# A change to a kernel

A Trainium2 kernel in Tile for eight cores. Each change is traced through the code before it is run; then its result is given, and at the end why.

## The inputs

From the reference program:

~~~python
D_MODEL = 1024
BATCH = 1
SEQ = 512
DEPTH = 1
CHUNK = 64
N_MEM = 256
HEAD_DIM = 64
FOX_HEADS = 8
CHUNK_HEADS = 8
FOX_WIDTH = FOX_HEADS * HEAD_DIM
CHUNK_WIDTH = CHUNK_HEADS * HEAD_DIM
IN_COLS = 3 * FOX_WIDTH + FOX_HEADS + 3 * CHUNK_WIDTH
Q_BLOCK = 128
LEFT_CHUNKS = 8
REL_CLIP = 128
NUM_REL = CHUNK + REL_CLIP
MEM_HEADS = 4
MEM_HEAD_DIM = D_MODEL // MEM_HEADS
D_FF = -(-8 * D_MODEL // 768) * 256
EPS = 1e-6
NEG_INF = -1e30
kernel_name = "hybrid_fox_chunkrel_memxattn_block"
_drawn_inputs = setup_float32
def setup_float32(seed: int = 0) -> dict:
    key = jax.random.key(0)
    ks = jax.random.split(key, 24)
    def nrm(k, shape, scale):
        return scale * jax.random.normal(k, shape, jnp.float32)
    def gain(k, n):
        return 1.0 + nrm(k, (DEPTH, n), 0.05)
    s_d = D_MODEL ** -0.5
    w_in = jnp.concatenate([
        nrm(ks[0], (DEPTH, D_MODEL, 3 * FOX_WIDTH), s_d),
        nrm(ks[1], (DEPTH, D_MODEL, FOX_HEADS), 0.1 * s_d),
        nrm(ks[2], (DEPTH, D_MODEL, 3 * CHUNK_WIDTH), s_d),
    ], axis=-1)
    b_fgate = jnp.linspace(3.0, 7.0, FOX_HEADS)[None, :] + nrm(ks[3], (DEPTH, FOX_HEADS), 0.3)
    return {
        "x": jax.random.normal(ks[4], (BATCH, SEQ, D_MODEL), jnp.float32),
        "mem": jax.random.normal(ks[5], (BATCH, N_MEM, D_MODEL), jnp.float32),
        "g_mix_pre": gain(ks[6], D_MODEL),
        "w_in": w_in,
        "b_fgate": b_fgate,
        "rel_bias": nrm(ks[7], (DEPTH, CHUNK_HEADS, NUM_REL), 0.5),
        "g_fox_out": gain(ks[8], FOX_WIDTH),
        "g_chunk_out": gain(ks[9], CHUNK_WIDTH),
        "w_out": nrm(ks[10], (DEPTH, D_MODEL, D_MODEL), s_d),
        "g_mix_post": gain(ks[11], D_MODEL),
        "g_mem_pre": gain(ks[12], D_MODEL),
        "g_mem_kv": gain(ks[13], D_MODEL),
        "w_mem_q": nrm(ks[14], (DEPTH, D_MODEL, D_MODEL), s_d),
        "w_mem_kv": nrm(ks[15], (DEPTH, D_MODEL, 2 * D_MODEL), s_d),
        "w_mem_o": nrm(ks[16], (DEPTH, D_MODEL, D_MODEL), s_d),
        "g_mem_post": gain(ks[17], D_MODEL),
        "g_ffn_pre": gain(ks[18], D_MODEL),
        "w_gate_up": nrm(ks[19], (DEPTH, D_MODEL, 2 * D_FF), s_d),
        "w_down": nrm(ks[20], (DEPTH, D_FF, D_MODEL), D_FF ** -0.5),
        "g_ffn_post": gain(ks[21], D_MODEL),
    }
def setup_float32(seed=0):
    import zlib
    import numpy as np
    out = dict(_drawn_inputs(seed))
    spreads = {}
    factors = {}
    for name, (base, spread) in spreads.items():
        noise = np.random.default_rng([zlib.crc32(name.encode()), seed]).standard_normal(out[name].shape)
        drawn = base * np.exp(spread * noise) if base else spread * noise
        out[name] = __import__('jax').numpy.asarray(drawn.astype(out[name].dtype))
    for name, factor in factors.items():
        out[name] = (out[name] * factor).astype(out[name].dtype)
    return out
def setup_inputs():
    return {k: jnp.asarray(v).astype(jnp.bfloat16) for k, v in setup_float32(0).items()}
~~~

## The kernel

This version passes the check below. Parts that the changes do not touch are left out, as marked.

~~~python
import concourse.bass as bass
from concourse import mybir
BF = mybir.dt.bfloat16
F32 = mybir.dt.float32
ACT = mybir.ActivationFunctionType
OP = mybir.AluOpType
AX = mybir.AxisListType
NEG = -1e30
EPS = 1e-6
GROUPS = [list(range(8))]
SYNC = mybir.DependencyInfo(mybir.DependencyClass.Sync, mybir.DependencyReason.DATA)
def input_shard_spec():
    return {
        "mem": (None, "hbm", None),
        "w_mem_q": (None, None, ("core_a", "core_b")),
        "w_mem_o": (None, ("core_a", "core_b"), None),
    }
def kernel(tc, ins, outs):
    nc = tc.nc
    out = outs[0]
    V, S, T, P, G = nc.vector, nc.scalar, nc.tensor, nc.sync, nc.gpsimd
    def after(dma, inst):
        tc.add_manual_dep(dma.ins, inst.ins.name, SYNC, reason="hold a bulk load back")
    with (
        tc.manual_schedule(),
        tc.tile_pool(name="w", bufs=1) as wp,
        tc.tile_pool(name="rot", bufs=2) as rp,
        tc.tile_pool(name="att", bufs=4) as tp8,
        tc.tile_pool(name="dram", bufs=1, space=bass.MemoryType.DRAM) as dp,
        tc.tile_pool(name="psS", bufs=4, space=bass.MemoryType.PSUM) as pS,
        tc.tile_pool(name="psM", bufs=3, space=bass.MemoryType.PSUM) as pM,
        tc.tile_pool(name="psW", bufs=1, space=bass.MemoryType.PSUM) as pW,
    ):
        pools = {"S": pS, "M": pM, "W": pW}
        def ps(tag="M", shape=(128, 512), dt=F32):
            return pools[tag].tile(list(shape), dt, tag="ps" + tag, name="ps" + tag)
        ecm = tc.tile_pool(name="early", bufs=1)
        ep = ecm.__enter__()
        ident = wp.tile([128, 128], BF, name="ident")
        V.memset(ident[:], 0.0)
        fk = wp.tile([128, 2], F32, name="fk")
        V.memset(fk[:, 0:1], 1.0)
        V.memset(fk[:, 1:2], 0.0)
        ones = wp.tile([128, 512], BF, name="ones")
        V.memset(ones[:], 1.0)
        jrev = wp.tile([128, 128], BF, name="jrev")
        V.memset(jrev[:], 0.0)
        triu = wp.tile([128, 128], BF, name="triu")
# ... lines 49 to 55 stand in the diff
            epsb[n] = wp.tile([128, 1], F32, name=f"eps{n}")
            V.memset(epsb[n][:], n * EPS)
        pair = wp.tile([128, 128], F32, name="pair")
        V.memset(pair[:], 0.0)
        mfl = wp.tile([128, 256], F32, name="mfl")
        V.memset(mfl[:], 0.0)
        nlf = wp.tile([128, 8, 2], BF, name="nlf")
        V.memset(nlf[:], 0.0)
        nlo = wp.tile([128, 8, 2], BF, name="nlo")
        V.memset(nlo[:], 0.0)
        hl = wp.tile([128, 4, 64], BF, name="hl")
        V.memset(hl[:], 0.0)
# ... lines 68 to 76 stand in the diff
        h0 = (gpid % 4) * 2
# ... lines 78 to 128 stand in the diff
        wk = ep.tile([128, 8, 256], BF, name="wk")
# ... lines 130 to 156 stand in the diff
        vpid = nc.vector.partition_id()
        flag = wp.tile([128, 1], F32, name="flag")
# ... lines 159 to 177 stand in the diff
        mT = ep.tile([128, 8, 128], BF, name="mT")
        wqT = ep.tile([128, 2, 1024], BF, name="wqT")
        kvT = ep.tile([128, 4, 128], BF, name="kvT")
        am = wp.tile([128, 8, 128], BF, name="am")
        bm = wp.tile([128, 1024], BF, name="bm")
        def mem_t():
            t = ps("M", (128, 1024), BF)
            for k in range(8):
                T.transpose(t[:, k * 128:k * 128 + 128], mems[:, k * 128:k * 128 + 128], ident[:])
            S.copy(mT[:].rearrange("p a b -> p (a b)"), t[:])
        def mem_wq(d):
            t = ps("M", (128, 1024), BF)
            for k in range(8):
                T.transpose(t[:, k * 128:k * 128 + 128], wq[:, k, d * 128:d * 128 + 128], ident[:])
            if d == 0:
                S.copy(wqT[:, d, :], t[:])
            else:
# ... lines 195 to 339 stand in the diff
            t = ps("M", (128, 1024), BF)
            for h in range(2):
# ... lines 342 to 362 stand in the diff
                kt = b * 4 + k
                for d in range(2):
                    T.matmul(t[:, k * 128:k * 128 + 128], lhsT=wqT[:, d, kt * 128:kt * 128 + 128], rhs=kvT[:, d, :], start=(d == 0), stop=(d == 1))
            V.tensor_tensor(out=am[:, b * 4:b * 4 + 4, :], in0=t[:].rearrange("p (a b) -> p a b", a=4),
                            in1=gm16[:, b * 4:b * 4 + 4].unsqueeze(2).to_broadcast([128, 4, 128]), op=OP.mult)
        def mem_b(n):
            t = ps("M")
# ... lines 370 to 415 stand in the diff
            return ap.rearrange("p (a b) -> p a b", a=8)
        def gb(g):
            return g.unsqueeze(2).to_broadcast([128, 8, 64])
        def rstd(src_sq, name, dt=F32):
            t = ps("M")
            for k in range(8):
                T.matmul(t[:, 0:64], lhsT=ones[:, 0:128], rhs=src_sq[:, k * 64:k * 64 + 64], start=(k == 0), stop=(k == 7))
            l = rp.tile([128, 64], F32, name="rstdl")
            S.activation(out=l[:], in_=t[:, 0:64], func=ACT.Ln, bias=epsb[1024][:])
            r = wp.tile([128, 64], dt, name=name)
            S.activation(out=r[:], in_=l[:], func=ACT.Exp, scale=-0.5)
            return r
        def rbb(r):
            return r[:].unsqueeze(1).to_broadcast([128, 8, 64])
        def proj64(w, rhs):
            t = ps("S")
            for c in range(8):
                for k in range(8):
                    T.matmul(t[:, c * 64:c * 64 + 64], lhsT=w[:, k, c * 128:c * 128 + 128], rhs=rhs(k), start=(k == 0), stop=(k == 7))
            return t
        def post(y, g, res, name, nwarm):
            sq = wp.tile([128, 512], BF, name="post_sq")
            S.activation(out=sq[:], in_=y[:], func=ACT.Square)
            yg = wp.tile([128, 512], BF, name="post_yg")
            V.tensor_tensor(out=r8(yg[:]), in0=r8(y[:]), in1=gb(g), op=OP.mult)
            r = rstd(sq, name + "r", BF)
            if nwarm:
                warm(sq[:, 0:128], nwarm)
            u = wp.tile([128, 512], BF, name="post_u")
            V.tensor_tensor(out=r8(u[:]), in0=r8(yg[:]), in1=rbb(r), op=OP.mult)
# ... lines 446 to 460 stand in the diff
            mem_a(0)
            mem_a(1)
            osq = wp.tile([128, 512], BF, name="post_sq")
            S.activation(out=osq[:], in_=of, func=ACT.Square)
# ... lines 465 to 471 stand in the diff
                T.matmul(t[:, (k // 4) * 64:(k // 4) * 64 + 64], lhsT=ones[:, 0:128], rhs=osq[:, k * 64:k * 64 + 64], start=(k % 4 == 0), stop=(k % 4 == 3))
            ro = wp.tile([128, 128], F32, name="ro")
            isqrt(ro[:], t[:, 0:128], 512)
            mem_kv(1)
            onr = rp.tile([128, 512], BF, name="tmpb")
            for b in range(2):
                V.tensor_tensor(out=onr[:, b * 256:b * 256 + 256].rearrange("p (a b) -> p a b", a=4), in0=og[:, b * 256:b * 256 + 256].rearrange("p (a b) -> p a b", a=4),
                                in1=ro[:, b * 64:b * 64 + 64].unsqueeze(1).to_broadcast([128, 4, 64]), op=OP.mult)
            mix = proj64(wout, lambda k: onr[:, k * 64:k * 64 + 64])
            x1 = post(mix, gpo, xTo, "p1", 0)
            mem_b(0)
            bcopy = mem_b(1)
            incb = cc.remote_dma_broadcast_einops(ball[:], bm[:], remote_sem=cc.sems[1], repeat="R p f -> S p R f")
            cc.wait_inc(cc.sems[0], inca, acquire=[aall[:]])
            cc.wait_inc(cc.sems[1], incb, acquire=[ball[:]])
        gpp = ps("M")
        for q in range(4):
            T.matmul(gpp[32 * q:32 * q + 32, 0:256], lhsT=ones[0:1, 0:32], rhs=gprow[:, 256 * q:256 * q + 256], start=True, stop=True, tile_position=(0, 32 * q))
        gpost = wp.tile([128, 256], BF, name="gpost")
        S.activation(out=gpost[:], in_=gpp[:, 0:256], func=ACT.Copy, scale=32.0)
        ecm.__exit__(None, None, None)
        lcm = tc.tile_pool(name="late", bufs=1, reuse_waits="tile")
# ... lines 494 to 497 left out
        wdr = ins["w_down"][0]
        hold = P.dma_start(out=wg[:], in_=wgu[:, :, bass.ds(pid * 352, 352)])
        after(hold, bcopy)
        P.dma_start(out=wu[:], in_=wgu[:, :, bass.ds(pid * 352 + 2816, 352)])
        P.dma_start(out=wd[:, 0:2, :], in_=wdr[bass.ds(pid * 352, 256), :].rearrange("(k p) c -> p k c", p=128))
        P.dma_start(out=wd[0:96, 2, :], in_=wdr[bass.ds(pid * 352 + 256, 96), :])
        gcomb = wp.tile([128, 8], F32, name="gcomb")
        G.tensor_tensor(out=gcomb[:], in0=gmpo, in1=gfpre, op=OP.mult)
        x1g = wp.tile([128, 512], BF, name="x1g")
        G.tensor_tensor(out=r8(x1g[:]), in0=r8(x1[:]), in1=gb(gfpre), op=OP.mult)
        x1q = wp.tile([128, 512], BF, name="post_sq")
        V.tensor_tensor(out=x1q[:], in0=x1[:], in1=x1[:], op=OP.mult)
        sc = ps("S")
        r2p = ps("M")
        def sc_mm(k):
            for h in range(2):
                T.matmul(sc[64 * h:64 * h + 64, :], lhsT=x1[:, k * 64:k * 64 + 64],
# ... lines 515 to 517 left out
        for k in range(8):
            for h in range(2):
                T.matmul(r2p[64 * h:64 * h + 64, 0:1], lhsT=x1q[:, k * 64:k * 64 + 64], rhs=ones[:, 0:1], start=(k == 0), stop=(k == 7))
        for k in range(4, 8):
            sc_mm(k)
        warm(x1q[:, 0:128], 7)
        r2 = wp.tile([128, 1], F32, name="r2")
        isqrt(r2[:], r2p[:, 0:1], 1024)
# ... lines 526 to 528 left out
        pe = rp.tile([128, 512], BF, name="tmpa")
        pn = rp.tile([128, 512], BF, name="tmpb")
        rzz = wp.tile([128, 2], F32, name="rzz")
        ptp = ps("M", (128, 1024), BF)
        pT = wp.tile([128, 4, 128], BF, name="pT")
        V.tensor_reduce(out=mx[:], in_=sc[:].rearrange("p (a b) -> p a b", a=2), axis=AX.X, op=OP.max, negate=True)
        V.tensor_scalar(out=nb[:], in0=mx[:], scalar1=r2[:], scalar2=None, op0=OP.mult)
        for a in range(2):
            cs = slice(a * 256, a * 256 + 256)
            S.activation(out=pe[:, cs], in_=sc[:, cs], func=ACT.Exp, scale=r2[:], bias=nb[:, a:a + 1], accum_out=zz[:, a:a + 1])
        for a in range(2):
# ... lines 540 to 542 left out
            for b in range(2 * a, 2 * a + 2):
                T.transpose(ptp[:, b * 128:b * 128 + 128], pn[:, b * 128:b * 128 + 128], ident[:])
            V.tensor_copy(pT[:, 2 * a:2 * a + 2, :].rearrange("p a b -> p (a b)"), ptp[:, cs])
            if a == 0:
                warm(pn[:, 0:128], 2)
        ca = ps("S")
        for a in range(2):
            for c in range(8):
                for b in (2 * a, 2 * a + 1):
                    for h in range(2):
                        T.matmul(ca[:, c * 64:c * 64 + 64], lhsT=ball[:, b + 4 * h, c * 128:c * 128 + 128], rhs=pT[:, b, 64 * h:64 * h + 64],
                                 start=(a == 0 and c == 0 and b == 0 and h == 0), stop=True, skip_group_check=True)
# ... lines 555 to 557 left out
        with tc.collective(replica_groups=GROUPS, shared_outs=[hA[:], hB[:], r3a[:]], sems=3) as cc:
            sq = wp.tile([128, 512], BF, name="post_sq")
            S.activation(out=sq[:], in_=ca[:], func=ACT.Square)
# ... lines 561 to 563 left out
            warm(sq[:, 0:128], 6)
            xg = rp.tile([128, 512], BF, name="tmpa")
            incs = []
            for b, dst in enumerate((hA, hB)):
                hs = slice(256 * b, 256 * b + 256)
                u = rp.tile([128, 256], BF, name="hu")
                V.tensor_tensor(out=u[:].rearrange("p (a b) -> p a b", a=4), in0=ygg[:, hs].rearrange("p (a b) -> p a b", a=4),
                                in1=rr[:].unsqueeze(1).to_broadcast([128, 4, 64]), op=OP.mult)
                V.tensor_tensor(out=xg[:, hs], in0=u[:], in1=x1g[:, hs], op=OP.add)
                incs.append(cc.remote_dma_broadcast_einops(dst[:], xg[:, hs], remote_sem=cc.sems[b], repeat="R p f -> S p R f"))
            yg = wp.tile([128, 512], BF, name="post_u")
            V.tensor_tensor(out=r8(yg[:]), in0=r8(ca[:]), in1=gb(gmpo), op=OP.mult)
            V.tensor_tensor(out=r8(yg[:]), in0=r8(yg[:]), in1=rbb(rr), op=OP.mult)
            x2 = wp.tile([128, 512], BF, name="p2x")
            V.tensor_tensor(out=x2[:], in0=yg[:], in1=x1[:], op=OP.add)
            x2q = wp.tile([128, 512], BF, name="post_sq")
            V.tensor_tensor(out=x2q[:], in0=x2[:], in1=x2[:], op=OP.mult)
            warm(xg[:, 0:128], 7)
            r3 = rstd(x2q, "r3")
            S.preload_act_table_set("silu_and_others")
            incs.append(cc.remote_dma_broadcast_einops(r3a[:], r3[:], remote_sem=cc.sems[2], repeat="R p f -> S p R f"))
# ... lines 585 to 588 left out
        xb = ps("M", (128, 1024), BF)
        for th in range(2):
            for c in range(8):
                q = c // 2
                T.transpose(xb[32 * q:32 * q + 32, th * 256 + (c % 2) * 128:th * 256 + (c % 2) * 128 + 128], x2[:, c * 64 + th * 32:c * 64 + th * 32 + 32], ident[:], tile_position=(0, 32 * q))
        x2r = lp.tile([128, 512], BF, name="x2r")
        S.copy(x2r[:], xb[:, 0:512])
# ... lines 596 to 598 left out
        def gu(t3, which, k0):
            n = 128 if t3 < 2 else 96
            if k0 == 0:
                accs[t3, which] = ps("S" if t3 < 2 else "M")
            a, w = accs[t3, which], (wg, wu)[which]
            for k in range(k0, k0 + 4):
                T.matmul(a[0:n, :], lhsT=w[:, k, t3 * 128:t3 * 128 + n], rhs=ht[k][0][:, :, ht[k][1] * 64:ht[k][1] * 64 + 64], start=(k == 0), stop=(k == 7))
        def gate_out(t3):
            n = 128 if t3 < 2 else 96
            gs = rp.tile([128, 512], F32, name="gs")
            V.tensor_tensor(out=gs[0:n, :], in0=accs[t3, 0][0:n, :], in1=r3f[0:n, :], op=OP.mult)
            sg = rp.tile([128, 512], BF, name="sg")
            S.activation(out=sg[0:n, :], in_=gs[0:n, :], func=ACT.Silu)
            sr = rp.tile([128, 512], F32, name="sr")
            G.tensor_tensor(out=sr[0:n, :], in0=sg[0:n, :], in1=r3f[0:n, :], op=OP.mult)
# ... lines 614 to 633 left out
        S.preload_act_table_set("natural_log_exp_and_others")
# ... lines 635 to 638 left out
        with tc.collective(replica_groups=GROUPS, shared_outs=[p_[:] for p_ in precs] + [f_[:] for f_ in fall], sems=6) as cc:
            incs = []
            def down_mm(t, c, e, th, t3s):
                for t3 in t3s:
                    n = 128 if t3 < 2 else 96
                    T.matmul(t[:, e * 256:e * 256 + 256], lhsT=wd[0:n, t3, c * 128:c * 128 + 128], rhs=actv[0:n, t3, :, th * 32:th * 32 + 32],
                             start=(t3 == 0 and e == 0), stop=True, skip_group_check=True)
            def down(th, pc):
                part = lp.tile([128, 8, 4, 32], BF, name=f"part{th}{pc}")
                ts = [ps("S"), ps("S")]
# ... lines 649 to 653 left out
                for b in range(2):
                    for e in range(2):
                        down_mm(ts[b], pc * 4 + b * 2 + e, e, th, (2,) if th == 0 and pc == 0 else range(3))
                    o = part[:, :, 2 * b:2 * b + 2, :]
# ... lines 658 to 660 left out
                    else:
                        S.copy(o, tv)
                i = th * 2 + pc
                incs.append(cc.remote_dma_broadcast_einops(precs[i][:].rearrange("p r b f -> p r (b f)"), part[:].rearrange("p s b f -> p s (b f)"), remote_sem=cc.sems[i], rearrange="R p S f -> S p R f"))
            def reduce(y, th, pc):
                for r in range(8):
                    for e in range(2):
                        for q in (2 * pc, 2 * pc + 1):
                            T.matmul(y[32 * q:32 * q + 32, e * 128:e * 128 + 128], lhsT=precs[th * 2 + pc][:, r, (q % 2) * 2 + e, :], rhs=ident[:],
                                     start=(r == 0 and e == 0), stop=True, skip_group_check=True, tile_position=(0, 32 * q))
            fins = {}
            def final_a(y, th):
                yj = rp.tile([128, 256], BF, name="yj")
                yss = rp.tile([128, 1], F32, name="yss")
                S.activation(out=yj[:], in_=y[:, 0:256], func=ACT.Square, accum_out=yss[:])
                yg = rp.tile([128, 256], F32, name="yg")
                V.tensor_tensor(out=yg[:], in0=y[:, 0:256], in1=gpost[:], op=OP.mult)
                fins[th] = (yss, yg)
            def final_b(th):
                yss, yg = fins[th]
                yp = ps("M")
                T.matmul(yp[:, 0:1], lhsT=pair[:], rhs=yss[:], start=True, stop=True)
                yr = rp.tile([128, 1], F32, name="yr")
                isqrt(yr[:], yp[:, 0:1], 1024)
                fin = rp.tile([128, 256], BF, name="fin")
                V.scalar_tensor_tensor(out=fin[:], in0=yg[:], scalar=yr[:], in1=x2r[:, th * 256:th * 256 + 256], op0=OP.mult, op1=OP.add)
# ... lines 687 to 696 left out
            y0 = ps("M")
# ... lines 698 to 704 left out
            y1 = ps("M")
# ... lines 706 to 713 left out
~~~

## The check

Each version is built for the chip and then run in the instruction-level simulator with its race detector on. The run must end, and the outputs must be finite and agree with the reference within bounds. A version can fail by a data race, a semaphore race, a deadlock, NaN or inf, wrong values, a read of memory that it has not written, or a refusal by the build. The simulator fills memory that was never written with NaN and refuses most reads of bytes that still belong to an earlier tile. Tile gives a tile its slot at its first write; tiles of one tag take their slots in the order in which the code first writes them, while other ready work may be reordered; a deadlock over slots is found when the kernel is built.

## Change 1, to the kernel above

~~~diff
--- before.py
+++ after.py
@@ -49,7 +49,7 @@
         V.memset(triu[:], 1.0)
         mk = wp.tile([128, 128], F32, name="mk")
         V.memset(mk[:], 0.0)
-        onesf = wp.tile([128, 128], F32, name="onesf")
+        onesf = wp.tile([128, 1], F32, name="onesf")
         V.memset(onesf[:], 1.0)
         epsb = {}
         for n in (512, 1024):
@@ -68,9 +68,11 @@
         G.affine_select(out=ident[:], in_=ident[:], compare_op=OP.not_equal, fill=1.0, base=0,
                         pattern=[[-1, 128]], channel_multiplier=1)
         x = ins["x"][0]
-        xt = []
         grow = wp.tile([64, 128], BF, name="grow")
         S.dma_start(out=grow[0:8, :], in_=ins["g_mix_pre"][0].rearrange("(k p) -> k p", p=128))
+        bfb = wp.tile([128, 8], BF, name="bfb")
+        S.dma_start(out=bfb[:], in_=ins["b_fgate"][0:1, :].to_broadcast([128, 8]))
+        S.preload_act_table_set("natural_log_exp_and_others")
         rb = ins["rel_bias"][0]
         extd = dp.tile([2, 384], BF, name="extd")
         gpid = nc.gpsimd.partition_id()
@@ -78,51 +80,45 @@
         G.dma_start(out=extd[:, 64:256], in_=rb[bass.ds(h0, 2), :])
         G.dma_start(out=extd[:, 0:64], in_=rb[bass.ds(h0, 2), 0:64])
         G.dma_start(out=extd[:, 256:384].unsqueeze(2), in_=rb[bass.ds(h0, 2), 191:192].unsqueeze(1).to_broadcast([2, 128, 1]))
-        G.affine_select(out=triu[:], in_=triu[:], compare_op=OP.is_ge, fill=0.0, base=0,
-                        pattern=[[1, 128]], channel_multiplier=-1)
+        farb = wp.tile([128, 2, 1], BF, name="farb")
+        G.dma_start(out=farb[:], in_=rb[bass.ds(h0, 2), 191:192].unsqueeze(0).to_broadcast([128, 2, 1]))
         G.affine_select(out=mk[:], in_=mk[:], compare_op=OP.is_ge, fill=NEG, base=0,
                         pattern=[[1, 128]], channel_multiplier=-1)
+        gate0 = G.affine_select(out=triu[:], in_=triu[:], compare_op=OP.is_ge, fill=0.0, base=0,
+                                pattern=[[1, 128]], channel_multiplier=-1)
+        G.affine_select(out=jrev[:], in_=jrev[:], compare_op=OP.not_equal, fill=1.0, base=-127,
+                        pattern=[[1, 128]], channel_multiplier=1)
+        def load_g(n, nm, rows=8):
+            G.dma_start(out=grow[n:n + rows, :], in_=ins[nm][0].rearrange("(k p) -> k p", p=128))
+        load_g(16, "g_mem_pre")
+        load_g(40, "g_fox_out", 4)
+        load_g(44, "g_chunk_out", 4)
+        load_g(8, "g_mix_post")
         hank = wp.tile([128, 2, 256], BF, name="hank")
         ea = extd[:]
         G.dma_start(out=hank[:], in_=bass.AP(tensor=ea.tensor, offset=ea.offset, ap=[[1, 128], [384, 2], [1, 256]]))
-        def load_g(n, nm, rows=8):
-            G.dma_start(out=grow[n:n + rows, :], in_=ins[nm][0].rearrange("(k p) -> k p", p=128))
-        gkrow = wp.tile([8, 128], BF, name="gkrow")
-        G.dma_start(out=gkrow[:], in_=ins["g_mem_kv"][0].rearrange("(k p) -> k p", p=128))
-        gate1 = G.affine_select(out=jrev[:], in_=jrev[:], compare_op=OP.not_equal, fill=1.0, base=-127,
-                                pattern=[[1, 128]], channel_multiplier=1)
-        load_g(24, "g_mem_kv")
-        load_g(16, "g_mem_pre")
-        load_g(48, "g_fox_out", 4)
-        load_g(52, "g_chunk_out", 4)
-        load_g(8, "g_mix_post")
-        load_g(32, "g_mem_post")
-        load_g(40, "g_ffn_pre")
-        gate2 = G.affine_select(out=pair[:], in_=pair[:], compare_op=OP.not_equal, fill=1.0, base=0,
+        gate1 = G.affine_select(out=pair[:], in_=pair[:], compare_op=OP.not_equal, fill=1.0, base=0,
                                 pattern=[[-1, 128]], channel_multiplier=1)
-        S.preload_act_table_set("natural_log_exp_and_others")
-        for i in range(4):
-            t = ep.tile([128, 1024], BF, name=f"x{i}")
-            if i == 2:
-                pid = nc.sync.partition_id()
-            P.dma_start(out=t[:], in_=x[i * 128:(i + 1) * 128, :])
-            xt.append(t)
+        gkvb = ep.tile([128, 1024], BF, name="gkvb")
+        G.dma_start(out=gkvb[:], in_=ins["g_mem_kv"][0:1, :].to_broadcast([128, 1024]))
+        load_g(24, "g_mem_post")
+        load_g(32, "g_ffn_pre")
+        xt = [ep.tile([128, 1024], BF, name=f"x{i}") for i in range(4)]
         win = ins["w_in"][0].rearrange("(k p) c -> p k c", p=128)
-        cb = pid * 128 + (pid // 4) * 1032
         wf = wp.tile([128, 8, 2], BF, name="wf")
         wv = ep.tile([128, 8, 128], BF, name="wv")
         wqm = ep.tile([128, 8, 128], BF, name="wqm")
         wkm = ep.tile([128, 8, 128], BF, name="wkm")
+        mem = ep.tile([128, 1024], BF, name="mem")
+        for i in range(3):
+            P.dma_start(out=xt[i][:], in_=x[i * 128:(i + 1) * 128, :])
+        pid = nc.sync.partition_id()
+        cb = pid * 128 + (pid // 4) * 1032
+        P.dma_start(out=wf[:], in_=win[:, :, bass.ds((pid % 4) * 2 + 1536, 2)])
+        P.dma_start(out=xt[3][:], in_=x[384:512, :])
         P.dma_start(out=wqm[:], in_=win[:, :, bass.ds(cb, 128)])
-        P.dma_start(out=wf[:], in_=win[:, :, bass.ds((pid % 4) * 2 + 1536, 2)])
-        P.dma_start(out=wkm[:], in_=win[:, :, bass.ds(cb + 512, 128)])
-        bfb = wp.tile([128, 2], BF, name="bfb")
-        ph = (pid % 4) * 2
-        P.dma_start(out=bfb[:], in_=ins["b_fgate"][0:1, bass.ds(ph, 2)].to_broadcast([128, 2]))
-        farb = wp.tile([128, 2, 1], BF, name="farb")
-        P.dma_start(out=farb[:], in_=rb[bass.ds(ph, 2), 191:192].unsqueeze(0).to_broadcast([128, 2, 1]))
-        mem = ep.tile([128, 1024], BF, name="mem")
-        P.dma_start(out=mem[:], in_=ins["mem"][0])
+        after(P.dma_start(out=wkm[:], in_=win[:, :, bass.ds(cb + 512, 128)]), gate0)
+        after(P.dma_start(out=mem[:], in_=ins["mem"][0]), gate1)
         P.dma_start(out=wv[:], in_=win[:, :, bass.ds(cb + 1024, 128)])
         hd = pid // 2
         wkv = ins["w_mem_kv"][0].rearrange("(k p) c -> p k c", p=128)
@@ -130,27 +126,25 @@
         wvm = ep.tile([128, 8, 256], BF, name="wvm")
         wq = ep.tile([128, 8, 256], BF, name="wq")
         wo = ep.tile([128, 2, 1024], BF, name="wo")
-        after(P.dma_start(out=wq[:], in_=ins["w_mem_q"][0].rearrange("(k p) c -> p k c", p=128)), gate1)
+        P.dma_start(out=wq[:], in_=ins["w_mem_q"][0].rearrange("(k p) c -> p k c", p=128))
         P.dma_start(out=wk[:], in_=wkv[:, :, bass.ds(hd * 256, 256)])
-        after(P.dma_start(out=wvm[:], in_=wkv[:, :, bass.ds(hd * 256 + 1024, 256)]), gate2)
-        P.dma_start(out=wo[:], in_=ins["w_mem_o"][0].rearrange("(k p) c -> p k c", p=128))
         xown = ep.tile([64, 1024], BF, name="xown")
         P.dma_start(out=xown[:], in_=x[bass.ds(pid * 64, 64), :])
         wout = wp.tile([128, 8, 1024], BF, name="wout")
         wor = ins["w_out"][0].rearrange("(k p) c -> p k c", p=128)
-        for k in range(0, 8, 2):
+        for k in range(0, 4, 2):
             P.dma_start(out=wout[:, k:k + 2, :], in_=wor[:, k:k + 2, :])
         wgu = ins["w_gate_up"][0].rearrange("(k p) c -> p k c", p=128)
         def warm(dep, n):
             w = ps("W")
             for _ in range(n):
-                T.matmul(w[:, :], lhsT=dep, rhs=ones[:], start=True, stop=True)
+                T.matmul(w[0:dep.shape[-1], :], lhsT=dep, rhs=ones[:], start=True, stop=True)
         def isqrt(o, i, n):
             S.activation(out=o, in_=i, func=ACT.Ln, bias=epsb[n][:])
             return S.activation(out=o, in_=o, func=ACT.Exp, scale=-0.5)
         warm(ones[:, 0:128], 3)
         gT = wp.tile([128, 56], F32, name="gT")
-        gmix, gpo, gmp, gkv, gmpo, gfpre, goc = [gT[:, 8 * n:8 * n + 8] for n in range(7)]
+        gmix, gpo, gmp, gmpo, gfpre, goc = [gT[:, 8 * n:8 * n + 8] for n in range(6)]
         gps = ps("M", (128, 1024), BF)
         T.transpose(gps[:, 0:8], grow[0:8, :], ident[0:8, 0:8])
         V.tensor_scalar(out=gmix, in0=gps[:, 0:8], scalar1=32.0, scalar2=None, op0=OP.mult)
@@ -159,19 +153,44 @@
         V.tensor_copy(flag[:], fk[:, bass.ds(vpid // 4, 1)])
         nflag = wp.tile([128, 1], F32, name="nflag")
         V.tensor_scalar(out=nflag[:], in0=flag[:], scalar1=-1.0, scalar2=1.0, op0=OP.mult, op1=OP.add)
+        negf = wp.tile([128, 1], F32, name="negf")
+        V.tensor_scalar(out=negf[:], in0=flag[:], scalar1=-1.0, scalar2=None, op0=OP.mult)
+        bff = wp.tile([128, 2], F32, name="bff")
+        V.tensor_copy(bff[:], bfb[:, bass.ds((vpid % 4) * 2, 2)])
         hT = ep.tile([128, 8, 512], BF, name="hT")
         ss = wp.tile([128, 4], F32, name="ss")
         rx = wp.tile([128, 4], F32, name="rx")
+        def xpose(i, ks):
+            t = ps("S", (128, 1024), BF)
+            for k in ks:
+                T.transpose(t[:, k * 128:k * 128 + 128], xt[i][:, k * 128:k * 128 + 128], ident[:])
+            return t
+        def xout(i, t, ks):
+            k0, n = ks[0], len(ks)
+            V.tensor_copy(hT[:, k0:k0 + n, i * 128:i * 128 + 128], t[:, k0 * 128:k0 * 128 + n * 128].rearrange("p (a b) -> p a b", a=n))
+        fps = ps("M")
+        def gate_mm(i):
+            for k in range(8):
+                T.matmul(fps[:, 2 * i:2 * i + 2], lhsT=hT[:, k, i * 128:i * 128 + 128], rhs=wf[:, k, :], start=(k == 0), stop=(k == 7))
         for i in range(4):
             junk = rp.tile([128, 1024], BF, name="junk")
             S.activation(out=junk[:], in_=xt[i][:], func=ACT.Square, accum_out=ss[:, i:i + 1])
-            t = ps("S", (128, 1024), BF)
-            for k in range(8):
-                T.transpose(t[:, k * 128:k * 128 + 128], xt[i][:, k * 128:k * 128 + 128], ident[:])
+        for i in range(3):
+            t = xpose(i, range(8))
             warm(xt[i][:, 0:128], 1)
-            V.tensor_copy(hT[:, :, i * 128:i * 128 + 128], t[:].rearrange("p (a b) -> p a b", a=8))
+            if i == 2:
+                V.tensor_tensor(out=wf[:], in0=wf[:], in1=gmix.unsqueeze(2).to_broadcast([128, 8, 2]), op=OP.mult)
+                V.tensor_scalar(out=mfl[:, 0:128], in0=mk[:], scalar1=flag[:], scalar2=None, op0=OP.mult)
+            xout(i, t, range(8))
+        for i in range(3):
+            gate_mm(i)
+        warm(wf[:].rearrange("p a b -> p (a b)"), 2)
+        t0 = xpose(3, range(4))
+        t1 = xpose(3, range(4, 8))
+        xout(3, t0, range(4))
+        xout(3, t1, range(4, 8))
         isqrt(rx[:], ss[:], 1024)
-        V.tensor_scalar(out=mfl[:, 0:128], in0=mk[:], scalar1=flag[:], scalar2=None, op0=OP.mult)
+        gate_mm(3)
         mss = wp.tile([128, 1], F32, name="mss")
         mr = wp.tile([128, 1], F32, name="mr")
         mems = ep.tile([128, 1024], BF, name="mems")
@@ -195,145 +214,130 @@
                 V.tensor_copy(wqT[:, d, :], t[:])
         qT = wp.tile([128, 512], BF, name="qT")
         kT = wp.tile([128, 512], BF, name="kT")
-        for k in range(4):
-            V.tensor_scalar(out=wqm[:, k, :], in0=wqm[:, k, :], scalar1=gmix[:, k:k + 1], scalar2=None, op0=OP.mult)
-            S.activation(out=wqm[:, k + 4, :], in_=wqm[:, k + 4, :], func=ACT.Copy, scale=gmix[:, k + 4:k + 5])
-        V.tensor_tensor(out=wf[:], in0=wf[:], in1=gmix.unsqueeze(2).to_broadcast([128, 8, 2]), op=OP.mult)
-        G.tensor_tensor(out=wv[:], in0=wv[:], in1=gmix.unsqueeze(2).to_broadcast([128, 8, 128]), op=OP.mult)
-        fps = ps("M")
+        def scale_v(w, ks):
+            for k in ks:
+                V.tensor_scalar(out=w[:, k, :], in0=w[:, k, :], scalar1=gmix[:, k:k + 1], scalar2=None, op0=OP.mult)
+        def scale_s(w, ks):
+            for k in ks:
+                S.activation(out=w[:, k, :], in_=w[:, k, :], func=ACT.Copy, scale=gmix[:, k:k + 1])
         qp, kp = ps("S"), ps("S")
         def q_mm(k):
             T.matmul(qp[:], lhsT=wqm[:, k, :], rhs=hT[:, k, :], start=(k == 0), stop=(k == 7))
         def k_mm(k):
             T.matmul(kp[:], lhsT=wkm[:, k, :], rhs=hT[:, k, :], start=(k == 0), stop=(k == 7))
-        warm(hT[:, 0, 384:512], 1)
-        for k in range(4):
-            q_mm(k)
-        for i in range(4):
-            for k in range(8):
-                T.matmul(fps[:, 2 * i:2 * i + 2], lhsT=hT[:, k, i * 128:i * 128 + 128], rhs=wf[:, k, :], start=(k == 0), stop=(k == 7))
         rhl = wp.tile([128, 2, 4], BF, name="rhl")
+        fl = wp.tile([128, 4, 2], F32, name="fl")
+        z = wp.tile([128, 4, 2], F32, name="z")
+        az = wp.tile([128, 4, 2], F32, name="az")
+        lz = wp.tile([128, 4, 2], F32, name="lz")
+        nl = wp.tile([128, 4, 2], F32, name="nl")
+        scale_v(wqm, (0, 1))
+        V.tensor_tensor(out=fl[:], in0=fps[:, 0:8].rearrange("p (a b) -> p a b", a=4), in1=rx[:].unsqueeze(2).to_broadcast([128, 4, 2]), op=OP.mult)
+        V.tensor_tensor(out=z[:], in0=fl[:], in1=bff[:].unsqueeze(1).to_broadcast([128, 4, 2]), op=OP.add)
+        V.scalar_tensor_tensor(out=az[:], in0=z[:], scalar=-1.0, in1=z[:], op0=OP.mult, op1=OP.max)
         V.tensor_copy(rhl[:, 0, :], rx[:])
         V.tensor_tensor(out=rhl[:, 1, :], in0=rx[:], in1=rhl[:, 0, :], op=OP.subtract)
-        fl = wp.tile([128, 4, 2], F32, name="fl")
-        V.tensor_tensor(out=fl[:], in0=fps[:, 0:8].rearrange("p (a b) -> p a b", a=4), in1=rx[:].unsqueeze(2).to_broadcast([128, 4, 2]), op=OP.mult)
-        for k in range(4, 8):
+        scale_v(wqm, (2, 3))
+        scale_s(wqm, (4, 5))
+        S.activation(out=lz[:], in_=az[:], func=ACT.Exp, scale=-1.0)
+        S.activation(out=lz[:], in_=lz[:], func=ACT.Ln, bias=onesf[:, 0:1])
+        scale_s(wqm, (6, 7))
+        for k in range(4):
             q_mm(k)
         rbp = ps("M")
         for i in range(4):
             for b in range(2):
                 T.matmul(rbp[:, i * 128:i * 128 + 128], lhsT=rhl[:, b, i:i + 1].to_broadcast([128, 128]), rhs=ident[:], start=(b == 0), stop=(b == 1))
-        for k in range(4):
-            V.tensor_scalar(out=wkm[:, k, :], in0=wkm[:, k, :], scalar1=gmix[:, k:k + 1], scalar2=None, op0=OP.mult)
-        bff = wp.tile([128, 2], F32, name="bff")
-        V.tensor_copy(bff[:], bfb[:])
-        z = wp.tile([128, 4, 2], F32, name="z")
-        V.tensor_tensor(out=z[:], in0=fl[:], in1=bff[:].unsqueeze(1).to_broadcast([128, 4, 2]), op=OP.add)
-        az = wp.tile([128, 4, 2], F32, name="az")
-        V.scalar_tensor_tensor(out=az[:], in0=z[:], scalar=-1.0, in1=z[:], op0=OP.mult, op1=OP.max)
-        for k in range(4, 8):
-            S.activation(out=wkm[:, k, :], in_=wkm[:, k, :], func=ACT.Copy, scale=gmix[:, k:k + 1])
-        lz = wp.tile([128, 4, 2], F32, name="lz")
-        S.activation(out=lz[:], in_=az[:], func=ACT.Exp, scale=-1.0)
-        S.activation(out=lz[:], in_=lz[:], func=ACT.Ln, bias=onesf[:, 0:1])
         rbc = wp.tile([128, 512], F32, name="rbc")
         S.copy(rbc[:], rbp[:])
-        nfar = wp.tile([128, 2], F32, name="nfar")
-        V.tensor_scalar(out=nfar[:], in0=farb[:].rearrange("p a b -> p (a b)"), scalar1=nflag[:], scalar2=-1.0, op0=OP.mult, op1=OP.mult)
-        mfh = wp.tile([128, 2, 256], F32, name="mfh")
-        for h in range(2):
-            V.tensor_scalar(out=mfh[:, h, :], in0=mfl[:], scalar1=nfar[:, h:h + 1], scalar2=None, op0=OP.add)
-        V.memset(mfh[64:128, :, 0:64], NEG)
-        nl = wp.tile([128, 4, 2], F32, name="nl")
+        for k in range(4, 8):
+            q_mm(k)
         V.scalar_tensor_tensor(out=nl[:], in0=z[:], scalar=0.0, in1=lz[:], op0=OP.min, op1=OP.subtract)
-        V.tensor_scalar(out=nl[:], in0=nl[:], scalar1=flag[:], scalar2=-1.0, op0=OP.mult, op1=OP.mult)
-        V.tensor_copy(nlf[:, 4:8, :], nl[:])
-        V.tensor_tensor(out=nlo[:, 4:8, :], in0=nl[:], in1=nlf[:, 4:8, :], op=OP.subtract)
-        V.scalar_tensor_tensor(out=qT[:], in0=qp[:], scalar=0.125, in1=rbc[:], op0=OP.mult, op1=OP.mult)
-        for k in range(4):
-            k_mm(k)
+        V.tensor_scalar(out=nlf[:, 4:8, :], in0=nl[:], scalar1=negf[:], scalar2=None, op0=OP.mult)
+        V.scalar_tensor_tensor(out=nlo[:, 4:8, :], in0=nl[:], scalar=negf[:], in1=nlf[:, 4:8, :], op0=OP.mult, op1=OP.subtract)
         cps = ps("M")
         for j in range(4):
             for src in (nlf, nlo):
                 T.matmul(cps[:, 0:8], lhsT=triu[:] if j == 0 else ones[:, 0:128], rhs=src[:, 4 - j:8 - j, :], start=(j == 0 and src is nlf), stop=(j == 3 and src is nlo))
-        for k in range(4, 6):
-            k_mm(k)
+        scale_v(wkm, range(4))
+        scale_s(wkm, range(4, 8))
         c3 = cps[:, 0:8].rearrange("p (a b) -> p a b", a=4)
         hlv = hl[:].rearrange("p a (h b) -> p a h b", h=2)
         V.tensor_copy(hlv[:, :, :, 0], c3)
         V.tensor_tensor(out=hlv[:, :, :, 1], in0=c3, in1=hlv[:, :, :, 0], op=OP.subtract)
-        mj = rp.tile([128, 1024], BF, name="junk")
-        S.activation(out=mj[:], in_=mem[:], func=ACT.Square, accum_out=mss[:])
-        isqrt(mr[:], mss[:], 1024)
+        nfar = wp.tile([128, 2], F32, name="nfar")
+        G.tensor_scalar(out=nfar[:], in0=farb[:].rearrange("p a b -> p (a b)"), scalar1=nflag[:], scalar2=-1.0, op0=OP.mult, op1=OP.mult)
+        mfh = wp.tile([128, 2, 256], F32, name="mfh")
+        for h in range(2):
+            G.tensor_scalar(out=mfh[:, h, :], in0=mfl[:], scalar1=nfar[:, h:h + 1], scalar2=None, op0=OP.add)
+        G.memset(mfh[64:128, :, 0:64], NEG)
+        for k in range(4):
+            k_mm(k)
         bps = ps("M")
         T.matmul(bps[:], lhsT=jrev[:], rhs=hank[:].rearrange("p a b -> p (a b)"), start=True, stop=True)
         rps = ps("M")
         for i in range(4):
             T.matmul(rps[0:64, i * 128:i * 128 + 128], lhsT=hl[:, i, :], rhs=ident[:], start=True, stop=True)
-        for k in range(6, 8):
-            k_mm(k)
         crow = wp.tile([64, 512], BF, name="crow")
         S.copy(crow[:], rps[0:64, :])
+        for k in range(4, 8):
+            k_mm(k)
+        V.scalar_tensor_tensor(out=qT[:], in0=qp[:], scalar=0.125, in1=rbc[:], op0=OP.mult, op1=OP.mult)
         biasT = wp.tile([128, 2, 256], BF, name="biasT")
         V.scalar_tensor_tensor(out=biasT[:].rearrange("p a b -> p (a b)"), in0=bps[:], scalar=nflag[:], in1=mfh[:].rearrange("p a b -> p (a b)"), op0=OP.mult, op1=OP.add)
         V.tensor_tensor(out=kT[:], in0=kp[:], in1=rbc[:], op=OP.mult)
-        V.tensor_scalar(out=mems[:], in0=mem[:], scalar1=mr[:], scalar2=None, op0=OP.mult)
-        gps2 = ps("W", (128, 1024), BF)
-        T.transpose(gps2[:, 56:64], gkrow[:], ident[0:8, 0:8])
-        V.tensor_scalar(out=gkv, in0=gps2[:, 56:64], scalar1=32.0, scalar2=None, op0=OP.mult)
+        mj = rp.tile([128, 1024], BF, name="junk")
+        S.activation(out=mj[:], in_=mem[:], func=ACT.Square, accum_out=mss[:])
+        isqrt(mr[:], mss[:], 1024)
+        scale_v(wv, range(4, 8))
+        G.tensor_tensor(out=wv[:, 0:4, :], in0=wv[:, 0:4, :], in1=gmix[:, 0:4].unsqueeze(2).to_broadcast([128, 4, 128]), op=OP.mult)
+        G.scalar_tensor_tensor(out=mems[:], in0=mem[:], scalar=mr[:], in1=gkvb[:], op0=OP.mult, op1=OP.mult)
         gm16 = wp.tile([128, 8], F32, name="gm16")
         vv = wp.tile([128, 4, 128], BF, name="vv")
-        vt = ps("M")
         def vproj(i0):
-            for i in range(i0, i0 + 2):
+            vt = ps("M")
+            for i in range(2):
                 for k in range(8):
-                    T.matmul(vt[:, i * 128:i * 128 + 128], lhsT=hT[:, k, i * 128:i * 128 + 128], rhs=wv[:, k, :], start=(k == 0), stop=(k == 7))
-        def vout(i0):
-            for i in range(i0, i0 + 2):
-                S.activation(out=vv[:, i, :], in_=vt[:, i * 128:i * 128 + 128], func=ACT.Copy, scale=rx[:, i:i + 1])
+                    T.matmul(vt[:, i * 128:i * 128 + 128], lhsT=hT[:, k, (i0 + i) * 128:(i0 + i) * 128 + 128], rhs=wv[:, k, :], start=(k == 0), stop=(k == 7))
+            return vt
+        def vout(i0, vt):
+            for i in range(2):
+                S.activation(out=vv[:, i0 + i, :], in_=vt[:, i * 128:i * 128 + 128], func=ACT.Copy, scale=rx[:, i0 + i:i0 + i + 1])
         oT = wp.tile([128, 512], BF, name="oT")
-        pes, pts = {}, {}
-        def scores(i, part=None):
-            if part != 1:
-                scores_mm(i)
-            if part != 0:
-                scores_sm(i)
-        sps = {}
-        def scores_mm(i):
+        sps, pes, pts, rzs = {}, {}, {}, {}
+        def scores(i):
             q0, w = i * 128, (i + 1) * 128
-            sp = [ps("S"), ps("S")]
+            if i > 1:
+                sp = [ps("S")[:, 0:w] for _ in range(2)]
+                full = None
+            else:
+                full = ps("S")
+                sp = [full[:, h * w:h * w + w] for h in range(2)]
             for h in range(2):
-                T.matmul(sp[h][:, 0:w], lhsT=ones[32 * h:32 * h + 2, 0:128], rhs=crow[32 * h:32 * h + 2, 0:w], start=True, stop=True)
-            for h in range(2):
+                T.matmul(sp[h], lhsT=ones[32 * h:32 * h + 2, 0:128], rhs=crow[32 * h:32 * h + 2, 0:w], start=(full is None or h == 0), stop=True, skip_group_check=True)
                 if i > 0:
                     T.matmul(sp[h][:, q0 - 128:q0], lhsT=biasT[:, h, 128:256], rhs=ident[:], start=False, stop=True, skip_group_check=True)
                 T.matmul(sp[h][:, q0:w], lhsT=biasT[:, h, 0:128], rhs=ident[:], start=False, stop=True, skip_group_check=True)
-            for h in range(2):
                 hp = slice(64 * h, 64 * h + 64)
-                T.matmul(sp[h][:, 0:w], lhsT=qT[hp, q0:w], rhs=kT[hp, 0:w], start=False, stop=True, skip_group_check=True)
-            sps[i] = sp
-        def scores_sm(i):
-            sp, w = sps[i], (i + 1) * 128
+                T.matmul(sp[h], lhsT=qT[hp, q0:w], rhs=kT[hp, 0:w], start=False, stop=True, skip_group_check=True)
+            sps[i] = (sp, full)
+        def softmax(i):
+            (sp, full), w = sps[i], (i + 1) * 128
             nm = tp8.tile([128, 2], F32, name="nm")
             zs = tp8.tile([128, 2], F32, name="zs")
             pe = [tp8.tile([128, 512], BF, name=f"pe{h}") for h in range(2)]
+            if full is not None:
+                V.tensor_reduce(out=nm[:], in_=full[:, 0:2 * w].rearrange("p (a b) -> p a b", a=2), axis=AX.X, op=OP.max, negate=True)
             for h in range(2):
-                V.tensor_reduce(out=nm[:, h:h + 1], in_=sp[h][:, 0:w], axis=AX.X, op=OP.max, negate=True)
-                S.activation(out=pe[h][:, 0:w], in_=sp[h][:, 0:w], func=ACT.Exp, bias=nm[:, h:h + 1], accum_out=zs[:, h:h + 1])
+                if full is None:
+                    V.tensor_reduce(out=nm[:, h:h + 1], in_=sp[h], axis=AX.X, op=OP.max, negate=True)
+                S.activation(out=pe[h][:, 0:w], in_=sp[h], func=ACT.Exp, bias=nm[:, h:h + 1], accum_out=zs[:, h:h + 1])
             pes[i] = (pe, zs)
-        rzs = {}
         def zrec(i):
             rz = tp8.tile([128, 2], BF, name="rz")
             with nc.allow_low_precision(reason="the factor is rounded like the probabilities it scales"):
                 V.reciprocal(out=rz[:], in_=pes[i][1][:])
             rzs[i] = rz
-        def zbc(i):
-            t = ps("M")
-            for h in range(2):
-                T.matmul(t[64 * h:64 * h + 64, 0:128], lhsT=rzs[i][:, h:h + 1].to_broadcast([128, 64]), rhs=ident[:], start=True, stop=True)
-            rzb = tp8.tile([128, 128], F32, name="rzb")
-            S.copy(rzb[:], t[:, 0:128])
-            return rzb
         def flip(i):
             w = (i + 1) * 128
             pt = tp8.tile([128, 2, 512], BF, name="pt")
@@ -342,21 +346,28 @@
                 for j in range(i + 1):
                     cs = slice(h * w + j * 128, h * w + j * 128 + 128)
                     T.transpose(t[:, cs], pes[i][0][h][:, j * 128:j * 128 + 128], ident[:])
+            pts[i] = (pt, t)
+        def flip_out(i):
+            w = (i + 1) * 128
+            pt, t = pts[i]
             V.tensor_copy(pt[:, :, 0:w], t[:, 0:2 * w].rearrange("p (a b) -> p a b", a=2))
-            pts[i] = pt
-        def pv(i, rzb):
+        def pv(i):
             q0, w = i * 128, (i + 1) * 128
             o = ps("M")
+            for h in range(2):
+                T.matmul(o[64 * h:64 * h + 64, 128:256], lhsT=rzs[i][:, h:h + 1].to_broadcast([128, 64]), rhs=ident[:], start=True, stop=True, skip_group_check=True)
+            rzb = tp8.tile([128, 128], F32, name="rzb")
+            S.copy(rzb[:], o[:, 128:256])
             for j in range(i + 1):
                 for h in range(2):
-                    T.matmul(o[64 * h:64 * h + 64, 0:128], lhsT=vv[:, j, 64 * h:64 * h + 64], rhs=pts[i][:, h, j * 128:j * 128 + 128], start=(j == 0), stop=(j == i))
-            V.tensor_tensor(out=oT[:, q0:w], in0=o[:, 0:128], in1=rzb[:], op=OP.mult)
+                    T.matmul(o[64 * h:64 * h + 64, 0:128], lhsT=vv[:, j, 64 * h:64 * h + 64], rhs=pts[i][0][:, h, j * 128:j * 128 + 128], start=(j == 0), stop=(j == i), skip_group_check=True)
+            return V.tensor_tensor(out=oT[:, q0:w], in0=o[:, 0:128], in1=rzb[:], op=OP.mult)
         def mem_kv(s):
             t = ps("M")
             for d in range(2):
                 for k in range(8):
                     T.matmul(t[:, d * 128:d * 128 + 128], lhsT=(wk, wvm)[s][:, k, d * 128:d * 128 + 128], rhs=mT[:, k, :], start=(k == 0), stop=(k == 7))
-            S.copy(kvT[:, 2 * s:2 * s + 2, :].rearrange("p a b -> p (a b)"), t[:, 0:256])
+            S.activation(out=kvT[:, 2 * s:2 * s + 2, :].rearrange("p a b -> p (a b)"), in_=t[:, 0:256], func=ACT.Copy, scale=32.0)
         def mem_a(b):
             t = ps("M")
             for k in range(4):
@@ -370,46 +381,48 @@
             for d in range(2):
                 T.matmul(t[:], lhsT=kvT[:, 2 + d, :], rhs=wo[:, d, n * 512:n * 512 + 512], start=(d == 0), stop=(d == 1))
             return S.copy(bm[:, n * 512:n * 512 + 512], t[:])
-        scores(3)
-        scores(2)
-        vproj(0)
-        for w_ in (wk, wvm):
-            G.tensor_tensor(out=w_[:], in0=w_[:], in1=gkv.unsqueeze(2).to_broadcast([128, 8, 256]), op=OP.mult)
-        gprow = wp.tile([1, 1024], BF, name="gprow")
-        G.dma_start(out=gprow[:], in_=ins["g_ffn_post"][:, :])
-        for b in (32, -32, 64, -64, 96, -96):
-            G.affine_select(out=pair[:], in_=pair[:], compare_op=OP.not_equal, fill=1.0, base=b,
-                            pattern=[[-1, 128]], channel_multiplier=1)
-        zrec(3)
-        flip(3)
-        scores(1, 0)
-        vproj(2)
-        vout(0)
-        flip(2)
-        z3 = zbc(3)
-        mem_t()
-        scores(1, 1)
-        vout(2)
-        zrec(2)
-        pv(3, z3)
-        scores(0)
-        z2 = zbc(2)
-        zrec(1)
-        flip(1)
-        pv(2, z2)
-        zrec(0)
-        mem_kv(0)
-        z1 = zbc(1)
-        flip(0)
-        z0 = zbc(0)
-        pv(1, z1)
-        mem_wq(0)
-        pv(0, z0)
         orecv = wp.tile([128, 8, 64], BF, name="orecv")
         with tc.collective(replica_groups=GROUPS, shared_outs=[orecv[:]], sems=1) as cc:
             (sem,) = cc.sems
+            scores(3)
+            scores(2)
+            v0 = vproj(0)
+            softmax(3)
+            v2 = vproj(2)
+            vout(0, v0)
+            softmax(2)
+            vout(2, v2)
+            scores(1)
+            zrec(3)
+            flip(3)
+            flip_out(3)
+            softmax(1)
+            scores(0)
+            zrec(2)
+            flip(2)
+            flip_out(2)
+            softmax(0)
+            pv(3)
+            zrec(1)
+            flip(1)
+            flip_out(1)
+            pv(2)
+            zrec(0)
+            flip(0)
+            flip_out(0)
+            pv(1)
+            gate2 = pv(0)
             inc = cc.remote_dma_broadcast_einops(orecv[:], oT[:].rearrange("p (s f) -> p s f", s=8), remote_sem=sem, rearrange="R p S f -> S p R f")
+            gprow = wp.tile([1, 1024], BF, name="gprow")
+            G.dma_start(out=gprow[:], in_=ins["g_ffn_post"][:, :])
+            for b in (32, -32, 64, -64, 96, -96):
+                G.affine_select(out=pair[:], in_=pair[:], compare_op=OP.not_equal, fill=1.0, base=b,
+                                pattern=[[-1, 128]], channel_multiplier=1)
             cc.wait_inc(sem, inc, acquire=[orecv[:]])
+        after(P.dma_start(out=wout[:, 4:6, :], in_=wor[:, 4:6, :]), gate2)
+        P.dma_start(out=wout[:, 6:8, :], in_=wor[:, 6:8, :])
+        P.dma_start(out=wvm[:], in_=wkv[:, :, bass.ds(hd * 256 + 1024, 256)])
+        P.dma_start(out=wo[:], in_=ins["w_mem_o"][0].rearrange("(k p) c -> p k c", p=128))
         aall = wp.tile([128, 8, 8, 128], BF, name="aall")
         ball = wp.tile([128, 8, 1024], BF, name="ball")
         def r8(ap):
@@ -446,15 +459,18 @@
             xn = wp.tile([128, 512], BF, name=name + "x")
             V.tensor_tensor(out=xn[:], in0=u[:], in1=res[:], op=OP.add)
             return xn
+        mem_t()
+        mem_wq(0)
         mem_wq(1)
+        mem_kv(0)
         t = ps("S", (128, 1024), BF)
         for k in range(8):
             T.transpose(t[:, k * 64:k * 64 + 64], xown[:, k * 128:k * 128 + 128], ident[0:64, 0:64])
         gps3 = ps("W", (128, 1024), BF)
-        T.transpose(gps3[:, 0:56], grow[0:56, :], ident[0:56, 0:56])
+        T.transpose(gps3[:, 0:48], grow[0:48, :], ident[0:48, 0:48])
         xTo = wp.tile([128, 512], BF, name="xTo")
         V.tensor_scalar(out=gT[:, 8:24], in0=gps3[:, 8:24], scalar1=32.0, scalar2=None, op0=OP.mult)
-        V.tensor_scalar(out=goc, in0=gps3[:, 48:56], scalar1=float(512 ** 0.5), scalar2=None, op0=OP.mult)
+        V.tensor_scalar(out=goc, in0=gps3[:, 40:48], scalar1=float(512 ** 0.5), scalar2=None, op0=OP.mult)
         V.tensor_scalar(out=gm16[:], in0=gmp, scalar1=1.0 / 16, scalar2=None, op0=OP.mult)
         of = orecv[:].rearrange("p a b -> p (a b)")
         with tc.collective(replica_groups=GROUPS, shared_outs=[aall[:], ball[:]], sems=2, stream="w") as cc:
@@ -465,7 +481,7 @@
             og = rp.tile([128, 512], BF, name="tmpa")
             G.tensor_tensor(out=r8(og[:]), in0=orecv[:], in1=gb(goc), op=OP.mult)
             inca = cc.remote_dma_broadcast_einops(aall[:].rearrange("p r k s -> p r (k s)"), am[:].rearrange("p k s -> p (k s)"), remote_sem=cc.sems[0], repeat="R p f -> S p R f")
-            V.tensor_scalar(out=gT[:, 32:48], in0=gps3[:, 32:48], scalar1=32.0, scalar2=None, op0=OP.mult)
+            V.tensor_scalar(out=gT[:, 24:40], in0=gps3[:, 24:40], scalar1=32.0, scalar2=None, op0=OP.mult)
             V.tensor_copy(xTo[:], t[:, 0:512])
             t = ps("S")
             for k in range(8):
~~~

### Trace

1. The diff in order.
- `onesf` goes from [128,128] to [128,1].
- `bfb` becomes [128,8], loaded on S; `farb` moves to G; the activation table preload moves up.
- The G order changes. Gates become `gate0` (triu) and `gate1` (pair). `load_g` rows are renumbered, `gkrow` goes, and `gkvb` [128,1024] BF arrives.
- P loads are reordered. wout 4:8, `wvm` and `wo` move behind `gate2`.
- `warm` writes `w[0:dep.shape[-1], :]`. `gT` has six groups. `negf` is new and `bff` moves.
- Transposes split into `xpose`/`xout`; gate matmuls go to `fps` (M) earlier; tile 3 uses two S tiles.
- Weight scaling, nl/nlf/nlo, mfh and `mems` are reworked, partly on G.
- `vproj` takes one M tile per pair. Scores 0 and 1 each put both heads in one S bank. `pv` puts the broadcast in columns 128:256 of its own bank. kv evacuation gains scale 32.
- Attention moves inside the first collective; `mem_t`, `mem_wq(0)`, `mem_kv(0)` move after it. `gps3` reads 48 rows.

2. `onesf`: does a printed reader need more than column 0? The only one printed is `bias=onesf[:, 0:1]`. Closed for the printed lines.

3. `bfb` is filled from `[0:1, :]` to all 128 partitions, 8 columns. `bff` reads `bfb[:, bass.ds((vpid % 4) * 2, 2)]`; core 7 gives offset 6, ending at 8, in bounds. It picks the same pair as the old load at `(pid % 4) * 2`. `farb` uses `h0 = (gpid % 4) * 2`, the same value as the old `ph`.

4. Rows of `grow`: 0:8 mix_pre, 8:16 mix_post, 16:24 mem_pre, 24:32 mem_post, 32:40 ffn_pre, 40:44 fox, 44:48 chunk. All 48 are written before `T.transpose(gps3[:, 0:48], grow[0:48, :], ...)`. `gT` groups: gmix 0:8, gpo 8:16, gmp 16:24, gmpo 24:32, gfpre 32:40, goc 40:48. Writes are 0:8 early, 8:24, 40:48, then 24:40. Every group matches its rows; columns 48:56 have no printed reader.

5. Can the P queue and G queue block each other? P holds `wkm` for `gate0` and `mem` for `gate1`. Ahead of `gate1` on G are constant selects, loads from inputs, and `hank`, which waits only for G's own writes of `extd`. None reads a tile loaded on P. `pid` and `cb` are defined before the first dynamic P load. `gate2` is the V write of `oT` in `pv(0)`. Its inputs include wqm, wkm, wv, x, wf, hank and farb, all issued ahead of the held wout load. `wvm` is first read in `mem_kv(1)` and `wo` in `mem_b`, both later. No cycle.

6. The split transposes. S tiles: i=0,1,2, then t0, t1; t1 is the fifth and takes the slot of i=0, released by `xout(0)`, written earlier. `qp` and `kp` take slots released by `xout(1)` and `xout(2)`. `t1` has only columns 512:1024 written; `xout(3, t1, range(4, 8))` has k0=4, n=4 and reads 512:1024. Right.

7. `fps`: gates 0..2 then 3, each 8 matmuls into columns 2i:2i+2 with start at k=0. The Trainium skill's PSUM page says such a start clears bits over the bank but not data. Groups 0..2 are complete by then, so the values stay. `wf` is multiplied by gmix at i==2, before `gate_mm(0)`, and no second scaling remains. The warm on `wf` has 16 columns and an output `w[0:16, :]`; shapes agree.

8. M slots (3): gps, fps, rbp; cps reuses gps after the gmix read; bps reuses fps after `fl`; rps reuses rbp after `rbc`; v0 needs cps, whose two reads into `hlv` are written earlier. All releases precede in code order.

9. Gate arithmetic. Old: nl·flag·(−1), split into high and low. New: `nlf = nl*negf` rounded and `nlo = nl*negf - nlf`, with negf = −flag. The same values. `az`, `lz` and `z` are all written before their readers.

10. New G operands: `farb`, `nflag`, `mfl`, `nfar`, `mem`, `mr`, `gkvb`, `wv`, `gmix` are all in SBUF, so the rule against PSUM on that engine is kept. Can mfh be read stale? G writes the full [128,2,256], then NEG in partitions 64:128, and V reads it later through tile dependencies. On G itself each core reads only its own partitions. `G.scalar_tensor_tensor` is a form not seen on G in the printed passing lines. The Trainium skill does not say whether it is allowed there; elementwise work on G in SBUF is, so this is a residual doubt.

11. Memory scale. Old: weights times 32·g, mems = mem·mr. New: mems = mem·mr·g with raw g broadcast per column, and kvT scaled by 32 for both s=0 and s=1. k and v agree with the old product. `wv` halves: V scales 4:8, G scales 0:4, each once.

12. Shared score bank, i=1: w=256, h=0 writes 0:256 and h=1 writes 256:512, exactly one bank. `start=(full is None or h == 0)`: the h=0 ones matmul clears the bank's bits; h=1's ones matmul has start False, finds clear bits and overwrites. Bias and qk then add. i=0: columns 0:128 and 128:256, likewise. i=3 and i=2: full is None, so each bank starts itself.

13. Do different row tiles meet in that bank? The new neighbours are qk h=0 on rows 0:64 and ones h=1 on rows 32:34. Their array rows overlap at 32, so they are not disjoint tiles that can run side by side. The next, `ident`, uses all 128 rows, as does the one before each qk. The skill's collision is for row tiles of one tiling mode; this pair is a 64-row and a 32-row tile. Closed for this pair, with a small reserve.

14. `softmax` for i≤1 reduces `full[:, 0:2w]` as (2, w) into nm[:, 0:2], then exponentiates each half with its own bias. V and S on one bank are kept apart, since same-bank pairs of two engines are serialized.

15. `pv`: the broadcast matmuls write 128:256 on partitions 0:64 and 64:128, separate quadrants. S copies them, then j=0 starts columns 0:128, clearing bits only. The copy against PE's next write shares a bank and is serialized. Values survive and nothing accumulates onto 128:256.

16. Slots in attention. S: 3a, 3b, 2a, 2b; score 1 takes 3a after `softmax(3)`; score 0 takes 3b. M: v0, v2, flip3; flip2 needs v0 (`vout(0, v0)` done); o3 needs v2; flip1 needs flip3 (`flip_out(3)` done); o2 needs flip2; flip0 needs o3; o1 needs flip1; o0 needs o2. Each release is written before. `att` has 4 buffers for 4 blocks.

17. Indices: `vproj(2)` reads hT columns 256:512 into 0:256 of its tile; `vout(2)` writes vv[2], vv[3] with rx[2], rx[3]. `pts[i][0]` is the SBUF tile. `zbc` and `scores_sm` have no remaining printed call.

18. The collective: `orecv` is fresh, and the one send reads `oT` after all four `pv` writes. One wait, one send, one semaphore. `pair`'s six selects follow `gate1`, and its readers come at the end.

19. `gps3` takes the one W slot after the warms; its last read, gT 24:40, sits where the former 32:48 read sat. M tiles for `mem_t`, `mem_wq` and `mem_kv` are each evacuated in the same function.

20. Space: `gkvb` adds 2048 B, `onesf` gives back 480 B and `gkrow` goes; growth is small.

21. Weighing: no step reached a fault. The riskiest new access is the h=1 half of the shared score bank; its bits are settled by `start=(full is None or h == 0)` together with h=0 being issued first. Lesser doubts are the G three-operand instruction and the row-tile neighbours. The forecast is that the version passes.

Verdict before the run: it passes the check (chance of passing: 84 in 100).

### Result

The version was refused by the build.

~~~text
ValueError: I-442: Engine Pool is invalid for TensorScalarPtr instruction. Must be DVE. A scalar_tensor_tensor runs only on the Vector engine (DVE), and the compiler refuses the program. Use nc.vector.scalar_tensor_tensor
~~~

## Why change 1 failed

Another version passed the same check. Against the failing version (the hunks that bear on the fault; 2 others are left out):

~~~diff
--- before.py
+++ after.py
@@ -291,7 +291,8 @@
         isqrt(mr[:], mss[:], 1024)
         scale_v(wv, range(4, 8))
         G.tensor_tensor(out=wv[:, 0:4, :], in0=wv[:, 0:4, :], in1=gmix[:, 0:4].unsqueeze(2).to_broadcast([128, 4, 128]), op=OP.mult)
-        G.scalar_tensor_tensor(out=mems[:], in0=mem[:], scalar=mr[:], in1=gkvb[:], op0=OP.mult, op1=OP.mult)
+        G.tensor_tensor(out=gkvb[:], in0=mem[:], in1=gkvb[:], op=OP.mult)
+        G.tensor_scalar(out=mems[:], in0=gkvb[:], scalar1=mr[:], scalar2=None, op0=OP.mult)
         gm16 = wp.tile([128, 8], F32, name="gm16")
         vv = wp.tile([128, 4, 128], BF, name="vv")
         def vproj(i0):
~~~

The build stops at the line the change adds, `G.scalar_tensor_tensor(out=mems[:], in0=mem[:], scalar=mr[:], in1=gkvb[:], op0=OP.mult, op1=OP.mult)`. `G` is `nc.gpsimd`, the Pool engine. The message gives the deciding rule: the instruction is a TensorScalarPtr, Pool is invalid for it, and it must run on the Vector engine. Shapes, memories and values play no part; all four operands lie in SBUF, and it is the engine that is refused. It is the only `G.scalar_tensor_tensor` printed; the others are issued on `V`.

The kernel before the change formed `mems` with `V.tensor_scalar` from `mem` and `mr`, and applied the memory gain to the weights. The change folds the gain in as a third operand, and so reaches for the fused form on Pool.

The first hunk of the repair splits it: `G.tensor_tensor(out=gkvb[:], in0=mem[:], in1=gkvb[:], op=OP.mult)` and then `G.tensor_scalar(out=mems[:], in0=gkvb[:], scalar1=mr[:], ...)`. Both forms passed on Pool in that version. The product stays mem times gain times `mr`, apart from one more rounding to bfloat16 in `gkvb`. That cures the fault, since no refused instruction remains.

On a chip. The build refuses this version, so no program exists and nothing reaches a chip.

The trace in hindsight. Step 10 reached the deciding line and let it go. It noted that `G.scalar_tensor_tensor` is "a form not seen on G in the printed passing lines" and then kept it as "a residual doubt". Step 21 ranked it below the shared score bank. What it checked was the memory of the operands, which rules out only PSUM; the legality of the instruction on its engine was assumed from elementwise work in general.

The kernel before the change was a hint: on `G` it prints `tensor_tensor`, `affine_select` and DMAs, while every `scalar_tensor_tensor`, such as those for `az`, `nl` and `qT`, is on `V`. That pattern alone proves nothing, but it left this line without support and called for a lower chance than 84.

Step 13 let the neighbours on `ones[32 * h:32 * h + 2, 0:128]` and `qT[hp, q0:w]` pass because their rows overlap and because the collision that the skill reports as measured is between row tiles of one tiling mode. The step was right to keep a reserve. The run does not test it, because the build stopped first.

Step 10 also gives a false reason for `mfh`, that on `G` each core reads only its own partitions. In a Pool compute instruction the cores are counted from the operand's start partition. `G.memset(mfh[64:128, :, 0:64], NEG)` starts at partition 64, so its rows fall to other cores than those that wrote them in the preceding `G.tensor_scalar`, and the order of the two writes needs a wait between them. This played no part in the refusal.

To carry over. When a change moves or fuses elementwise work onto the Pool engine, check each instruction form against that engine as well as where its operands lie: by the message, `scalar_tensor_tensor` is valid only on the Vector engine.
